# A change to a kernel

A Trainium2 kernel in Tile. Each change is traced through the code before it is run; then its result is given, and at the end why.

## The inputs

From the reference program:

~~~python
D_MODEL = 1024
BATCH = 1
SEQ = 512
DEPTH = 1
D_MIX = D_MODEL
HEAD_DIM = 64
ATTN_HEADS = (D_MIX // 2) // HEAD_DIM
ATTN_DIM = ATTN_HEADS * HEAD_DIM
CONV_DIM = D_MIX - ATTN_DIM
CONV_K = 3
IDX_HEADS = 8
IDX_DIM = 64
IDX_SCALE = (IDX_DIM ** -0.5) * (IDX_HEADS ** -0.5)
TOPK_KEYS_MAX = 256
QUERY_BLOCK = 128
ROPE_THETA = 500000.0
ROPE_DIM = HEAD_DIM // 4
N_EXPERTS = 64
TOP_K_EXPERTS = 8
EXPERT_DIM = 256
SHARED_DIM = 256
ROUTED_SCALE = 2.5
DISPATCH_BLOCK = 128
EPS = 1e-6
IN_SPLITS = (CONV_DIM, CONV_DIM, CONV_DIM, ATTN_DIM, ATTN_DIM, ATTN_DIM,
             IDX_HEADS * IDX_DIM, IDX_DIM, IDX_HEADS)
IN_COLS = sum(IN_SPLITS)
DEPTH_2 = 2
CHUNK = 64
Q_BLOCK = 128
N_MIXERS = 2
N_A = (DEPTH_2 + 1) // 2
N_B = DEPTH_2 // 2
MLA_HEADS = 8
MLA_NOPE = 128
MLA_ROPE = 64
MLA_V = 128
MLA_Q_RANK = 384
MLA_KV_RANK = 256
MLA_IN = MLA_Q_RANK + MLA_KV_RANK + MLA_ROPE
ROPE_THETA_2 = 10000.0
DIFF_HEADS = 8
DIFF_HEAD_DIM = 64
DIFF_V = 2 * DIFF_HEAD_DIM
def setup_inputs(seed=0):
    out = dict(first_inputs(seed))
    for name, value in second_inputs(seed + 1).items():
        if name != "x":
            out[name + "_2"] = value
    return out
def setup_inputs(seed=0):
    import zlib
    import numpy as np
    out = dict(_drawn_inputs(seed))
    spreads = {}
    factors = {'q_norm_g': 8.0,
     'k_norm_g': 8.0,
     'kidx_norm_g': 5.12,
     'mla_g_q_2': 8.0,
     'mla_g_kv_2': 8.0,
     'diff_lam_k1_2': 2.908,
     'diff_lam_q2_2': 56.472,
     'diff_lam_k2_2': 200.0,
     'diff_g_sub_2': 70.75}
    for name, (base, spread) in spreads.items():
        noise = np.random.default_rng([zlib.crc32(name.encode()), seed]).standard_normal(out[name].shape)
        drawn = base * np.exp(spread * noise) if base else spread * noise
        out[name] = __import__('jax').numpy.asarray(drawn.astype(out[name].dtype))
    for name, factor in factors.items():
        out[name] = (out[name] * factor).astype(out[name].dtype)
    return out
~~~

## The kernel

This version passes the check below. Parts that the changes do not touch are left out, as marked.

~~~python
import math
from contextlib import ExitStack, contextmanager
import numpy as np
import concourse.bass as bass
import concourse.tile as tile
from concourse import mybir
from concourse.bass import IndirectOffsetOnAxis
from concourse._compat import with_exitstack
F32 = mybir.dt.float32
F32R = mybir.dt.float32r
BF16 = mybir.dt.bfloat16
I32 = mybir.dt.int32
AF = mybir.ActivationFunctionType
OP = mybir.AluOpType
AX = mybir.AxisListType
PSUM = bass.MemoryType.PSUM
DRAM = bass.MemoryType.DRAM
S = 512
D = 1024
NT = 4
HEADS = 8
NE = 64
CAP = 128
DFF = 2816
ALPHA = 4.0 ** 0.25
LAMBDA_INIT = 0.8 - 0.6 * math.exp(-0.3)
NEG = -1e30
SLOTS = 22
FIX, PAIRS = 2, 16
# ... lines 30 to 39 stand in the diff
CONV_FIRST, FILL = 20, 1.2
def _consts():
    c = {}
    c["ident"] = np.eye(128, dtype=np.float32)
    half = 8
    inv = (np.float32(500000.0) ** (-np.arange(half, dtype=np.float32) / np.float32(half))).astype(np.float32)
    c["invf"] = np.ascontiguousarray(np.broadcast_to(inv, (128, half)))
    invm = (np.float32(10000.0) ** (-np.arange(0, 64, 2, dtype=np.float32) / np.float32(64))).astype(np.float32)
    ang = (np.arange(S, dtype=np.float32)[:, None] * invm[None, :]).astype(np.float32).astype(np.float64)
    cos = np.cos(ang).astype(np.float32)
    sin = np.sin(ang).astype(np.float32)
    tab = np.concatenate([cos, cos, -sin, sin], axis=1)
    c["rope_m"] = np.ascontiguousarray(tab.reshape(NT, 128, 128).transpose(1, 0, 2))
    q = np.arange(128)[:, None]
    j = np.arange(512)[None, :] - 384
    dist = -np.abs(q - j).astype(np.float32)
    chunk = (j // 64) <= (q // 64)
    c["alibi"] = np.where(chunk, dist, np.float32(NEG)).astype(np.float32)
    c["cmask"] = np.where(chunk[:, 384:], np.float32(0), np.float32(NEG)).astype(np.float32)
    c["causal"] = np.where(j[:, 384:] <= q, np.float32(0), np.float32(NEG)).astype(np.float32)
    return c
class _Stream:
    def __init__(self, k, jobs, raw=4, ahead=1):
        self.k, self.jobs = k, jobs
        self.raw, self.ahead = raw, ahead
        self.nd = self.ns = self.ng = 0
        self.rawt, self.hl = {}, {}
        self.order = False
    def _load(self):
        ap = self.jobs[self.nd][0]
        if callable(ap):
            ap = ap()
        t = self.k.slot(F32, "wraw")
        if isinstance(ap, list):
            n, vs = 0, []
            for x in ap:
                v, n = self._part(t, n, x)
                vs.append(v)
            self.rawt[self.nd] = (t, n, vs)
        else:
            v, n = self._part(t, 0, ap)
            self.rawt[self.nd] = (t, n, v)
        self.nd += 1
    def _part(self, t, o, ap):
        shp = list(ap.shape)
        n = 1
        for s in shp[1:]:
            n *= s
        v = t[:shp[0], o:o + n]
        if len(shp) == 3:
            v = v.rearrange("p (a b) -> p a b", b=shp[2])
        elif len(shp) == 4:
            v = v.rearrange("p (a b c) -> p a b c", b=shp[2], c=shp[3])
        if len(shp) == 4:
            for i in range(shp[1]):
                self.k.nc.sync.dma_start(out=v[:, i], in_=ap[:, i])
        else:
            self.k.nc.sync.dma_start(out=v, in_=ap)
        return v, o + n
    def _split(self):
        i = self.ns
        kind = self.jobs[i][1]
        if kind:
            t, n, v = self.rawt.pop(i)
            H, L = self.k.slot(F32R, "wh"), self.k.slot(F32R, "wl")
            self.k.split(H[:, :n], L[:, :n], t[:, :n])
            self.hl[i] = (H, L, n, v)
        self.ns += 1
    def pump(self, freed):
        while self.nd < len(self.jobs) and self.nd < freed + self.raw:
            if callable(self.jobs[self.nd][0]) and not self.order:
                break
            self._load()
    def more(self):
        if self.ns < len(self.jobs):
            if self.ns not in self.rawt:
                self.pump(self.ns)
            self._split()
            self.pump(self.ns)
    def get(self, joint=False):
# ... lines 120 to 156 left out
class _K:
# ... lines 158 to 170 left out
    def slot(self, dt=F32, name="s", shape=None):
        t = self.heap.tile([128, 2048], dt, name=name, tag="h")
        return t
    def ps(self):
        return self.psum.tile([128, 512], F32, name="b", tag="b")
    def sm(self, shape, name, dt=F32, bufs=None):
        return self.small.tile(shape, dt, name=name, bufs=bufs)
# ... lines 178 to 183 left out
    def split(self, H, L, x, scale=None):
        nc = self.nc
        if scale is None:
            nc.scalar.activation(H, x, AF.Copy)
            nc.vector.tensor_tensor(out=L, in0=x, in1=H.bitcast(F32), op=OP.subtract)
        else:
            nc.scalar.activation(H, x, AF.Copy, scale=scale)
            nc.vector.scalar_tensor_tensor(L, x, scale, H.bitcast(F32), op0=OP.mult, op1=OP.subtract)
# ... lines 192 to 198 left out
    def rsqrt(self, v, n, scale, eps, name):
        V = self.nc.vector
        t = self.sm([128, n], "rs_t")
        V.tensor_scalar(t, v, scale, eps, OP.mult, OP.add)
# ... lines 203 to 227 left out
    def trs(self, H, L, srcs, scale=None):
# ... lines 229 to 236 left out
        self.split(H, L, v, scale)
# ... lines 238 to 242 left out
    def proj(self, hT, nk, tiles, n=512, hook=None, w=None):
        ps = [self.ps() for _ in range(NT)]
        for kc0 in tiles:
# ... lines 246 to 248 left out
            for kk in range(wH.shape[1]):
                kc = kc0 + kk
                xH, xL = hT(kc)
                for tt in range(NT):
                    q = slice(tt * 128, tt * 128 + 128)
                    self.mm3(ps[tt][:, :n], (xH[:, q], xL[:, q]), (wH[:, kk], wL[:, kk]), kc == 0, kc == nk - 1)
# ... lines 255 to 271 left out
    def part(self, hT, ps, tt, ws):
        q = slice(tt * 128, tt * 128 + 128)
        ks = [(kc0 + kk, w[0][:, kk], w[1][:, kk]) for kc0, w in ws for kk in range(w[0].shape[1])]
# ... lines 275 to 297 left out
    def chunks(self, name, n):
        t = {}
        def f(kc, cnt=1):
            j = kc // 4
            if j not in t:
                t[j] = [self.slot(F32R, name + x).rearrange("p (a b) -> p a b", b=512) for x in "hl"]
# ... lines 304 to 318 left out
    def tok_tiles(self, name):
        t = [self.slot(F32, name) for _ in range(2)]
# ... lines 321 to 346 left out
        V = self.nc.vector
# ... lines 348 to 351 left out
        V.tensor_tensor(out=A, in0=t[:, :, 0:16], in1=bc(cc), op=OP.mult)
        V.tensor_tensor(out=B[:, :, 0:8], in0=t[:, :, 8:16], in1=bc(ss[:, 0:8]), op=OP.mult)
        V.tensor_tensor(out=B[:, :, 8:16], in0=t[:, :, 0:8], in1=bc(ss[:, 8:16]), op=OP.mult)
        V.tensor_tensor(out=t[:, :, 0:16], in0=A, in1=B, op=OP.add)
    def rope_tables(self):
        nc, V = self.nc, self.nc.vector
# ... lines 358 to 364 left out
        V.tensor_tensor(out=ang, in0=pf[:, :, None].to_broadcast([128, NT, 8]),
                        in1=inv[:, None, :].to_broadcast([128, NT, 8]), op=OP.mult)
# ... lines 367 to 385 left out
        V.tensor_tensor(out=ra, in0=ra, in1=r, op=OP.max)
# ... lines 387 to 396 left out
    def heads_T(self, dst, ps, g=None, scale=None):
        nc, V = self.nc, self.nc.vector
# ... lines 399 to 406 left out
        def put(tt, t):
            H, L = dst(0, 4)
            q = slice(tt * 128, tt * 128 + 128)
            self.trs(H[:, :, q], L[:, :, q], [t[:, c * 128:c * 128 + 128] for c in range(4)], scale)
        for tt in range(NT):
# ... lines 412 to 418 left out
            else:
                nc.scalar.activation(t, ps[tt], AF.Copy)
# ... lines 421 to 428 left out
    def attn_block(self):
        nc, V, a, st = self.nc, self.nc.vector, self.a, self.st
        ccol = self.sm([128, 8], "ccol", bufs=1)
        nc.sync.dma_start(out=ccol, in_=a["c"][0].rearrange("(p k) -> p k", k=8))
        brow = self.slot(F32, "brow")
# ... lines 434 to 440 left out
        g1 = self.slot(F32, "g1")
# ... lines 442 to 452 left out
        junk = self.slot(F32, "junk")
# ... lines 454 to 456 left out
        ab = self.slot(F32, "ab")
        A1, B1 = ab[:, :1024], ab[:, 1024:]
        hT = self.chunks("ht", 8)
        def ada(n):
            ps = self.ps()
            nc.tensor.matmul(ps, ones[0:1, :], brow[0:1, n * 512:n * 512 + 512], start=True, stop=False)
            for j in range(2):
                w = st.get()
                for kk in range(4):
                    kc = 4 * j + kk
                    nc.tensor.matmul(ps, cb[:, kc, :], w[:, kk, :], start=False, stop=kc == 7)
            c = slice((n % 2) * 512, (n % 2) * 512 + 512)
            if n < 2:
                V.tensor_copy(B1[:, c], ps)
                for tt in range(NT):
                    V.tensor_tensor(out=X(tt)[:, c], in0=X(tt)[:, c], in1=B1[:, c], op=OP.add)
                return
            V.scalar_tensor_tensor(A1[:, c], ps, 1.0, g1[:, c], op0=OP.add, op1=OP.mult)
            for tt in range(NT):
                x = X(tt)[:, c]
                V.scalar_tensor_tensor(x, x, r1[:, tt:tt + 1], A1[:, c], op0=OP.mult, op1=OP.mult)
        def turn(n):
            for tt in range(NT):
                H, L = hT(4 * n, 4)
                q = slice(tt * 128, tt * 128 + 128)
                self.trs(H[:, :, q], L[:, :, q],
                         [X(tt)[:, (4 * n + i) * 128:(4 * n + i) * 128 + 128] for i in range(4)])
        ada(2)
        ada(0)
        gain = {}
        for n in ("q_norm_g", "k_norm_g", "kidx_norm_g"):
            gain[n] = self.const.tile([128, 64], F32, name=n)
            self.row(gain[n], a[n], 0, 64)
        wa = st.get()
        ada(3)
        turn(0)
        psq = [self.ps() for _ in range(NT)]
        def first(w, ks):
            for kc in ks:
                xH, xL = hT(kc)
                for tt in range(NT):
                    q = slice(tt * 128, tt * 128 + 128)
                    self.mm3(psq[tt], (xH[:, q], xL[:, q]), (w[0][:, kc % 4], w[1][:, kc % 4]), kc == 0, kc == 7)
        self.rope_tables()
        first(wa, (0, 1))
        ada(1)
        first(wa, (2, 3))
        turn(1)
        caus = self.const.tile([128, 128], F32, name="caus")
        nc.scalar.dma_start(out=caus, in_=a["causal"])
        gcol = {}
        for n, sc in (("q_norm_g", 0.125), ("k_norm_g", 1.0)):
            gcol[n] = self.const.tile([128, 1], F32, name="c" + n)
            for p in (0, 64):
                nc.scalar.dma_start(out=gcol[n][p:p + 64], in_=a[n][0].rearrange("(d o) -> d o", o=1))
                V.memset(gcol[n][p:p + 16], 1.0)
            V.tensor_scalar(gcol[n], gcol[n], sc, None, OP.mult)
        rows = [self.slot(F32, f"row{i}") for i in range(2)]
        self.gate1, self.B2 = rows[0][:, :1024], rows[0][:, 1024:]
        self.A2, self.gate2 = rows[1][:, :1024], rows[1][:, 1024:]
        todo = [8, 9, 6, 7, 4, 5, 10, 11]
        wait = []
        def ada_sum():
            n, t = wait.pop(0)
            ps = self.ps()
            c = slice((n % 4) * 512, (n % 4) * 512 + 512)
            nc.tensor.matmul(ps, ones, t, start=True, stop=True)
            r = rows[(n - 4) // 4][:, c]
            if n in (8, 9):
                V.scalar_tensor_tensor(r, ps, 1.0, r, op0=OP.add, op1=OP.add)
                V.tensor_tensor(out=r, in0=r, in1=self.gate2[:, (n - 8) * 512:(n - 8) * 512 + 512], op=OP.mult)
            else:
                V.tensor_tensor(out=r, in0=r, in1=ps, op=OP.add)
        fed, nf = [], [0]
        def ada_feed():
            fed.append([st.get() for _ in range(2)])
            nf[0] += 1
            if nf[0] == NR:
                self.row(self.gate2, a["norm2_g"], 0, 1024)
                self.row(self.A2, a["b_ada"], 4096, 1024)
            if nf[0] == NR + 1:
                self.row(rows[0], a["b_ada"], 2048, 2048)
            if nf[0] == NF:
                self.row(self.gate2, a["b_ada"], 5120, 1024)
            for _ in range(BU):
                next(aw)
        def ada_work():
            for i, n in enumerate(todo):
# ... lines 545 to 577 stand in the diff
        qiT = self.chunks("qit", 4)
        wb = st.get()
        ada_feed()
        for kc in range(4, 8):
            first(wb, (kc,))
            next(aw)
        self.todo.append(self.heads_T(qiT, psq))
        wH, wL = st.get()
        ada_feed()
        psk = self.ps()
        for kc in range(8):
            self.mm3(psk[:72], (wH[:, kc], wL[:, kc]), hT(kc), kc == 0, kc == 7)
            if kc % 2:
                next(aw)
        kw = self.t2k()[:72]
        nc.scalar.activation(kw, psk[:72], AF.Copy)
        kwt = self.sm([128, NT, 72], "kwt", bufs=1)
        kiT = self.slot(F32R, "kit")
        kiH, kiL = kiT[:, 0:512], kiT[:, 512:1024]
        def ki_post():
            yield
            pst = self.ps()
            for tt in range(NT):
                self.tr(pst[:, tt * 72:tt * 72 + 72], kw[:, tt * 128:tt * 128 + 128])
            V.tensor_copy(kwt, pst[:, :NT * 72].rearrange("p (t n) -> p t n", n=72))
            sq = self.t2k()[:, :256].rearrange("p (t n) -> p t n", n=64)
            nc.scalar.activation(sq, kwt[:, :, 0:64], AF.Square)
            ssk = self.sm([128, NT], "ssk", bufs=1)
            V.tensor_reduce(ssk, sq, AX.X, OP.add)
            rk = self.rsqrt(ssk, NT, 1.0 / 64, 1e-6, "rk")
            kd = self.t2k().rearrange("p (t n) -> p t n", n=128)
            for tt in range(NT):
                V.scalar_tensor_tensor(kd[:, tt, 0:64], kwt[:, tt, 0:64], rk[:, tt:tt + 1], gain["kidx_norm_g"],
                                       op0=OP.mult, op1=OP.mult)
                self.rope_p(kd[:, tt:tt + 1, 0:64], self.rc[:, tt], self.rs[:, tt])
                V.tensor_copy(kd[:, tt, 64:128], kd[:, tt, 0:64])
            yield
            yield
            self.trs(kiH.rearrange("p (a b) -> p a b", b=128), kiL.rearrange("p (a b) -> p a b", b=128),
                     [kd[:, tt] for tt in range(NT)])
            yield self
        self.todo.append(ki_post())
        bias = self.const.tile([128, 1280], F32R, name="selbias")
        boff = [0, 128, 384, 768]
        isc = float(np.float32(64 ** -0.5 * 8 ** -0.5))
        wk = self.slot(F32, "work")
        work = lambda qt: wk[:, (qt - 1) * 512:(qt - 1) * 512 + (qt + 1) * 128]
        def scores():
            for qt in (3, 2, 1):
                nk = (qt + 1) * 128
                w = work(qt)
                q = slice(qt * 128, qt * 128 + 128)
                for h in range(HEADS):
                    r0 = (h % 2) * 64
                    ps = self.ps()
                    QH, QL = qiT(h // 2)
                    self.mm3(ps[:, :nk], (QH[r0:r0 + 64, q], QL[r0:r0 + 64, q]),
                             (kiH[r0:r0 + 64, :nk], kiL[r0:r0 + 64, :nk]), True, True)
                    r = self.t2k()
                    nc.scalar.activation(r[:, :nk], ps[:, :nk], AF.Relu)
                    wi = kwt[:, qt, 64 + h:65 + h]
                    if h == 0:
                        V.tensor_scalar(w, r[:, :nk], wi, None, OP.mult)
                    else:
                        V.scalar_tensor_tensor(w, r[:, :nk], wi, w, op0=OP.mult, op1=OP.add)
                    if h % 4 == 3 and (qt > 1 or h < 7):
                        yield
                    if h == 7 and qt == 3:
                        for _ in range(TP):
                            yield
                V.tensor_scalar(w, w, isc, None, OP.mult)
                V.tensor_tensor(out=w[:, nk - 128:], in0=w[:, nk - 128:], in1=caus, op=OP.add)
        def topk():
            for _ in range(TK):
                yield
            V.tensor_copy(bias[:, 0:128], caus)
            yield from scores()
            for it in range(16):
                m8 = [self.sm([128, 8], "m8", bufs=6) for _ in range(3)]
                for qt in (3, 2, 1):
# ... lines 658 to 671 left out
        st.raw = RQ
        self.todo.insert(0, self.heads_T(qT, self.proj(hT, 8, (0, 4), hook=ada_feed), gain["q_norm_g"], gcol["q_norm_g"]))
        st.raw = RV
# ... lines 675 to 682 left out
        def conv():
            ws = []
            for c in range(4):
                w = lambda k: cw[:, k, c:c + 1]
                for i in range(3):
                    ws = ws or st.get()
                    wH, wL = ws.pop(0)
# ... lines 690 to 694 left out
                    if i == 0:
                        u, y = self.t2k(), self.t2k()
                        nc.scalar.activation(u, ps, AF.Copy)
# ... lines 698 to 711 left out
        while wait:
            ada_sum()
# ... lines 714 to 769 left out
        ws = [st.get() for _ in range(2)]
        st.more()
        self.by_tile(lambda tt: [self.part(mixa, self.ps(), tt, [(0, w)]) for w in ws], done, self.moe_begin(h2T))
# ... lines 773 to 810 left out
        nc, V = self.nc, self.nc.vector
# ... lines 812 to 814 left out
        sm = self.sm([128, 1], "sum", bufs=6)
        nc.scalar.activation(p[:, :nk], ps[:, :nk], AF.Exp, bias=nm, accum_out=sm)
        return p, sm
    def attend(self, heads, logits, value, fill=None, n=0, bufs=3, ready=None):
        V = self.nc.vector
# ... lines 820 to 830 left out
        def E(h, qt):
            if qt == 0:
                pT[h] = [self.slot(F32R, x).rearrange("p (a b) -> p a b", b=512) for x in ("pth", "ptl")]
# ... lines 834 to 905 left out
        nc, V, a, P = self.nc, self.nc.vector, self.a, self.outer
# ... lines 907 to 915 left out
        self.before = P.tile([128, 128], BF16, name="before")
# ... lines 917 to 942 left out
        nc, V = self.nc, self.nc.vector
# ... lines 944 to 952 left out
    def moe_block(self, hT, h2d, x1d):
        nc, V, a, st = self.nc, self.nc.vector, self.a, self.st
# ... lines 955 to 960 left out
        iota_b, pid, before, ident_b, ones = self.iota_b, self.pid, self.before, self.ident_b, self.ones
        rb, tie, evb, slot_row, idc = self.rb, self.tie, self.evb, self.slot_row, self.idc
        ms = self.slot(F32, "ms")
# ... lines 964 to 966 left out
        nc.scalar.activation(rt, self.head[0][2][:NE], AF.Copy)
# ... lines 968 to 1082 left out
        def route():
# ... lines 1084 to 1112 left out
            nc.scalar.activation(MT, psm[:NE], AF.Copy)
# ... lines 1114 to 1150 left out
            gT = self.slot(F32R, "gt")[:NE]
# ... lines 1152 to 1167 left out
        def shared():
# ... lines 1169 to 1173 left out
            t = self.slot(F32R, "sht")
# ... lines 1175 to 1189 left out
        def shared_down():
            wH, wL = st.get()
            sT = self.shT
            sh = self.slot(F32, "sh")
# ... lines 1194 to 1217 left out
        def xpose(x):
            t = self.slot(F32R, "xet")
# ... lines 1220 to 1226 left out
        def up(ps, xT, w, half):
            o = ps.rearrange("p (m n) -> p m n", m=2)
            for kk in range(4):
                kc = 4 * half + kk
                self.mm3(o, (xT[0][:, kc], xT[1][:, kc]), (w[0][:, :, kk], w[1][:, :, kk]), kc == 0, kc == 7)
# ... lines 1232 to 1241 left out
        def down(aT, w, gate, o, rows):
            for n in range(2):
# ... lines 1244 to 1247 left out
                if n:
                    nc.scalar.activation(o[rows, c], ps[rows], AF.Copy, scale=gate[rows])
# ... lines 1250 to 1275 left out
        def overflow():
# ... lines 1277 to 1309 left out
            tmp = self.slot(F32, "ms")[:NE].bitcast(BF16)
            oh = tmp[:, 0:NB4 * W].rearrange("p (a b) -> p a b", b=W)
            col = tmp[:, 1024:1024 + (NB4 + 2) * 128].rearrange("p (a b) -> p a b", b=128)
            V.tensor_copy(col[:, 0], cn[:, 2:3].to_broadcast([NE, 128]))
            V.tensor_copy(col[:, 1], pid[:NE].to_broadcast([NE, 128]))
            for b in range(NB4):
                V.tensor_scalar(oh[:, b], iota_b[:NE, :W], pl[:, b:b + 1], None, OP.is_equal)
                V.tensor_copy(col[:, 2 + b], base[:, b:b + 1].to_broadcast([NE, 128]))
            for i in range(3):
                for b in range(NB4):
                    nc.tensor.matmul(lst[:, i * W:i * W + W], col[:, i if i < 2 else 2 + b], oh[:, b],
# ... lines 1321 to 1330 left out
        for i, (op, u, m) in enumerate(ops):
# ... lines 1332 to 1362 left out
            else:
# ... lines 1364 to 1367 left out
                if m == 0:
                    outs[u] = []
                    for _ in nb:
                        if not half:
                            t = self.slot(F32, "eo")
# ... lines 1373 to 1381 left out
        with self.tc.For_i(0, nreg) as _:
# ... lines 1383 to 1386 left out
            for i in range(2):
                wv = self.slot(F32, f"ov_{i}")
# ... lines 1389 to 1392 left out
            wv = self.slot(F32, "ov_w2")
# ... lines 1394 to 1426 left out
            H, L = self.slot(F32R, "wh"), self.slot(F32R, "wl")
# ... lines 1428 to 1455 left out
    def ln_rows(self, g, b, l):
        t = self.slot(F32, "lnrow")
# ... lines 1458 to 1465 left out
        V = self.nc.vector
# ... lines 1467 to 1470 left out
        V.scalar_tensor_tensor(y, y, r, b, op0=OP.mult, op1=OP.add)
# ... lines 1472 to 1494 left out
        V = self.nc.vector
# ... lines 1496 to 1499 left out
    def out_proj(self, mix, X, rows, out, early):
        V = self.nc.vector
# ... lines 1502 to 1505 left out
        ws = [self.st.get() for _ in range(2)]
        self.by_tile(lambda tt: [self.part(mix, self.ps(), tt, [(4, w)]) for w in ws], done, [early] if early else ())
    def rope_f(self, t, tab):
        V = self.nc.vector
# ... lines 1510 to 1512 left out
        V.tensor_tensor(out=A[:, :, 0:32], in0=t[:, :, 32:64], in1=bc(tab[:, 64:96]), op=OP.mult)
        V.tensor_tensor(out=A[:, :, 32:64], in0=t[:, :, 0:32], in1=bc(tab[:, 96:128]), op=OP.mult)
        V.tensor_tensor(out=t, in0=t, in1=bc(tab[:, 0:64]), op=OP.mult)
        V.tensor_tensor(out=t, in0=t, in1=A, op=OP.add)
# ... lines 1517 to 1527 left out
    def mla_consts(self):
        nc, a = self.nc, self.a
        gq = self.slot(F32, "gq")
# ... lines 1531 to 1537 left out
    def mla_block(self, prep, xT, xd, out, early):
        nc, V, a, st = self.nc, self.nc.vector, self.a, self.st
# ... lines 1540 to 1543 left out
        ck = self.slot(F32R, "ck").rearrange("p (a b) -> p a b", b=512)
# ... lines 1545 to 1550 left out
        scale = 192.0 ** -0.5
# ... lines 1552 to 1597 left out
        def project(hp):
            qd, kd, vd = [self.slot(F32R, n) for n in ("qd", "kd", "vd")]
            wq, wk = st.get()
            for j in range(2):
# ... lines 1602 to 1604 left out
                self.split(qd[:, j * 512:j * 512 + 512], qd[:, 1024 + j * 512:1536 + j * 512], p, scale)
# ... lines 1606 to 1623 left out
        def rotate(tt, ps):
            t = self.t2k()
            nc.scalar.activation(t, ps, AF.Copy)
# ... lines 1627 to 1631 left out
            self.trs(H[:, :, q], L[:, :, q], [t[:, c * 128:c * 128 + 128] for c in range(4)], scale)
# ... lines 1633 to 1693 left out
    def ffn_block(self, l, X, xT, out, early):
        nc, V, a, st = self.nc, self.nc.vector, self.a, self.st
# ... lines 1696 to 1698 left out
        for half, (f0, f1) in enumerate(((0, 6), (6, 11))):
# ... lines 1700 to 1736 left out
            else:
# ... lines 1738 to 1741 left out
                ws = [(kc, st.get()) for kc in ks[:-1]]
                st.ahead = 1
                ws.append((ks[-1], st.get()))
                self.by_tile(lambda tt: [self.part(aT, self.ps(), tt, ws)], done, [early] if early else ())
# ... lines 1746 to 1751 left out
    def diff_block(self, xT, xd, out, early):
        nc, V, a, st = self.nc, self.nc.vector, self.a, self.st
        st.raw, st.ahead = 3, 1
        st.more()
        dc = self.slot(F32, "dc")
# ... lines 1757 to 1762 left out
        dr = self.slot(F32R, "dr")
# ... lines 1764 to 1775 left out
        V.tensor_tensor(out=nl, in0=lam[:, 1:2], in1=lam[:, 0:1], op=OP.subtract)
# ... lines 1777 to 1779 left out
        def project(hp):
            qd, kd, vd = [self.slot(F32R, n) for n in ("qd", "kd", "vd")]
# ... lines 1782 to 1927 left out
~~~

## The check

Each version is built for the chip and then run in the instruction-level simulator with its race detector on. The run must end, and the outputs must be finite and agree with the reference within bounds. A version can fail by a data race, a semaphore race, a deadlock, NaN or inf, wrong values, a read of memory that it has not written, or a refusal by the build. The simulator fills memory that was never written with NaN and refuses most reads of bytes that still belong to an earlier tile. Tile gives a tile its slot at its first write; tiles of one tag take their slots in the order in which the code first writes them, while other ready work may be reordered; a deadlock over slots is found when the kernel is built. The race detector takes semaphore waits and drains, with what follows from them, as order. Queue order serves between TensorE's matmuls and transposes, except in the row-tile case below; on another engine it does not order a compute instruction's write after an earlier compute instruction's read, whatever the distance. It also counts as data races, when nothing orders them, two engines on one PSUM bank and 32-partition quadrant, reads included; two matmuls from different row tiles of one tiling mode into one bank and quadrant; and two Pool instructions in which different Q7 cores both read or both write the same 16 partitions, the cores being counted from each operand's start partition. A wait on an engine's compute instruction covers its earlier compute instructions. Most reads of SBUF or PSUM bytes last written under another tensor's name are refused, padding included.

## Change 1, to the kernel above

~~~diff
--- before.py
+++ after.py
@@ -30,10 +30,9 @@
 CAPS = ((2, 128), (5, 192), (16, 128), (24, 96), (32, 80), (50, 64), (64, 48))
 LR=8; LA=2; MOE_RAW=7
 MORE=(5,6)
-NR=3; RQ=3; RV=2
+NR=2; RQ=3; RV=2
 NF=7
 BU=1
-ADA='aaaaaaaa'
 TC=3; TY=(1, 0, 0)
 TP=4
 TK=6
@@ -545,33 +544,19 @@
                 while not fed:
                     yield
                 ws = fed.pop(0)
-                if len(wait) > 1:
-                    ada_sum()
-                t = self.sm([128, 512], "p", bufs=3)
                 col = lambda j, kk: cs[:, 4 * j + kk:4 * j + kk + 1]
-                if ADA[i] == "d":
-                    for j in range(2):
-                        for kk in range(4):
-                            x, c = ws[j][:, kk], col(j, kk)
-                            if j + kk:
-                                V.scalar_tensor_tensor(t, x, c, t, op0=OP.mult, op1=OP.add)
-                            else:
-                                V.tensor_scalar(t, x, c, None, OP.mult)
-                            if kk % 2:
-                                yield
-                else:
-                    ts = self.slot(F32, "adap")
-                    for j in range(2):
-                        for kk in range(4):
-                            x = ts[:, kk * 512:kk * 512 + 512]
-                            if ADA[i] == "p" or ADA[i] == "h" and kk % 2:
-                                nc.gpsimd.tensor_scalar(x, ws[j][:, kk], col(j, kk), None, OP.mult)
-                            else:
-                                nc.scalar.activation(x, ws[j][:, kk], AF.Copy, scale=col(j, kk))
-                            if j + kk:
-                                nc.gpsimd.tensor_tensor(out=t, in0=x if j or kk > 1 else ts[:, :512], in1=t if j or kk > 1 else x, op=OP.add)
-                            if kk % 2:
-                                yield
+                for j in (1, 0):
+                    for kk in (2, 3, 0, 1):
+                        x = ws[j][:, kk]
+                        nc.scalar.activation(x, x, AF.Copy, scale=col(j, kk))
+                        if kk % 2:
+                            yield
+                    if j and wait:
+                        ada_sum()
+                t = ws[0]
+                for x, y in ((t, ws[1]), (t[:, 0:2], t[:, 2:4]), (t[:, 0], t[:, 1])):
+                    nc.gpsimd.dma_start(out=x, in_=y, accum_op=OP.add)
+                t = t[:, 0]
                 wait.append((n, t))
             yield self
         aw = ada_work()
~~~

### Trace

1. The diff, hunk by hunk.
   - Constants: `NR` goes from 3 to 2, and `ADA` is removed. `NR` sets at which feed `row1` (`A2`, `gate2`) and then `row0` (`gate1`, `B2`), both slots of tag "h", are first written.
   - `ada_work`: the sum under `len(wait) > 1`, the small tile "p" [128,512] (bufs=3) and the heap slot "adap" all go.
   - New: ScalarE scales `ws[j][:, kk]` in place; `ada_sum()` moves to after the `j = 1` half.
   - New: three accumulating DMAs from `nc.gpsimd` fold [128,4,512] twice over, down to [128,512], and `t[:, 0]` of the raw stream tile goes into `wait`.

2. Is `ADA` read again after its removal? Its only printed uses are `ADA[i] == "d"`, `"p"` and `"h"`, and all are in deleted lines. With the string all "a", the passing code took the ScalarE multiply with Pool adds. The left-out lines cannot be searched.

3. Is the arithmetic the same? The eight products are `ws[j][:, kk] * cs[:, 4j+kk]`.
   - First trip: `j=1, kk=2`, column 6. Then columns 7, 4, 5. Then `j=0`: 2, 3, 0, 1. Each of the eight columns occurs once.
   - DMA 1: `t += ws[1]`, so chunk kk holds products kk and 4+kk.
   - DMA 2: `t[:, 0:2] += t[:, 2:4]`, so chunk 0 holds 0, 4, 2, 6 and chunk 1 holds 1, 5, 3, 7.
   - DMA 3: `t[:, 0] += t[:, 1]` holds all eight.
   
   The sum is complete and float32 throughout; only its association differs. The ones matmul still takes a [128,512] F32 operand.

4. Are the new operands legal? `activation(x, x, AF.Copy, scale=col(j, kk))` has a [128,1] scale and SBUF in and out at identical addresses, and the deleted call used the same scale form. The DMAs accumulate, which the Trainium skill's page "DMA: Bandwidth & Descriptors" ties to the GpSimd queue, and `nc.gpsimd` issues them. Both sides are F32, so there is no cast. The longest run per partition is 4*512 = 2048 elements, which equals the inline adder's stated maximum on trn2. Sources and destinations are disjoint: chunks 2-3 into 0-1, then 1 into 0. No destination element is named twice in one DMA. PSUM is not touched.

5. Are the three DMAs ordered against each other? The same page warns that two DMAs through one queue are not ordered and that an accumulate reads its destination before writing it. DMA 2 reads chunks 2-3 and rewrites 0-1, all written by DMA 1; DMA 3 overlaps DMA 2 in both ranges. Each pair is a read-after-write or a write-after-write on one tile, and each is a separate instruction traced by Tile. Tile's access history turns such pairs into completion-semaphore waits, so queue order is not being relied on. DMA 1 also follows the eight ScalarE writes through the same tracking. The later `nc.tensor.matmul(ps, ones, t, ...)` reads bytes written by DMA 3 in the same tile, and is likewise traced.

6. Which waits left with the removed code? The Pool adds waited on ScalarE's writes to "adap", and the matmul waited on Pool. The replacements are the DMA's wait on ScalarE and the matmul's wait on the DMA. No explicit semaphore is written by hand on either side.

7. Does the generator keep its pace? Before: a yield at odd `kk`, four per item. Now the order 2, 3, 0, 1 yields after 3 and after 1 for each `j`, again four. The callers' `next(aw)` counts remain valid.

8. Is a row ready before `ada_sum` reads it? `ada_feed` appends, increments `nf[0]`, emits the rows, and only then calls `next(aw)`.
   - Item 0 (n=8) runs over nexts 1 to 4. Next 5, in the `wb` loop, emits its DMAs and goes idle, since `fed` is empty.
   - Feed 2 sets `nf[0]` = 2 = `NR`, so `gate2` gets `norm2_g` and `A2` gets `b_ada`. Only then does next 6 pop item 1.
   - Item 1's third step sums n=8, which reads `rows[1][:, 0:512]` and `gate2[:, 0:512]`, both written. With the old 3, these would have been read unwritten; the constant change closes that.
   - n=6 is item 2, summed inside item 3, so `nf[0]` is at least 4; `rows[0]` is loaded at 3.
   - n=10 is item 6, popped at feed 7 or later, after `nf[0] == NF` reloads `gate2`.
   - n=11 is left for `while wait: ada_sum()`.

9. Could the feed 7 overwrite of `gate2` precede the use of `norm2_g` by n=9? That sum now comes in the middle of item 2; previously it came at the start of item 3. The use moves earlier in trace order, so the distance to feed 7 grows.

10. Do the heap slots still suffice? Before, an active item held `ws[0]`, `ws[1]` and "adap": three slots. Now its first half holds `ws[0]`, `ws[1]` and the previous item's `ws[0]`: three, then two after the mid-item sum. Idle, the count is one where it was zero. At a feed, that extra one stands while new loads are issued, where "adap" used to come just afterwards, so that peak is equal. `NR` brings `row1` forward from feed 3 to feed 2 and `row0` from feed 4 to feed 3: one more slot during each of those intervals. The full occupancy against `SLOTS = 22` depends on left-out lines and on `raw`, so the total cannot be formed. A deadlock is possible here but not shown.

11. Is PSUM strained? `ada_sum` still takes one bank, fills it with one matmul and evacuates it with VectorE in the same call. It moves by a few yields and is never held across one. The small pool gains no tile, so it cannot overflow through this change.

12. Weighing. No certain fault appears: the arithmetic is complete, the rows precede their sums, and the operands meet the stated rules. The riskiest access is the accumulating chain on the raw tile, closed by separate `dma_start` calls that Tile tracks as overlapping accesses. The remaining doubt is slot occupancy around feeds 2 to 4 and in the idle interval, which would show as a deadlock at the build. The forecast is that the version passes.

Verdict before the run: it passes the check (chance of passing: 71 in 100).

### Result

The version passed the check. It also gave the right result on a Trainium2 chip.

## Why change 1 passed

A near version read memory that it had not written, or went out of bounds:

~~~text
RuntimeError: Attempt to read data for sbuf tensor row1_417 (id: 77) accessed memory that's potentially conflicting with
  - x_92 (line 171, id: 12)
~~~

From that version to this one:

~~~diff
--- before.py
+++ after.py
@@ -31,5 +31,5 @@
 LR=8; LA=2; MOE_RAW=7
 MORE=(5,6)
-NR=3; RQ=3; RV=2
+NR=2; RQ=3; RV=2
 NF=7
 BU=1
~~~

The place most easily broken is the first `ada_sum()`, which for n=8 reads `rows[1]` and half of `gate2`. The change runs it one item earlier. Before, `len(wait) > 1` held it until item 2 was popped, which needs feed 3. Now `if j and wait` runs it midway through item 1.

Counted by `next(aw)`: feed 1 gives next 1, and the `wb` loop gives nexts 2 to 5. Feed 2 gives next 6, and the `psk` loop's odd `kc` give 7 to 10. Next 8 performs the sum, before any feed 3. With `NR=2`, `if nf[0] == NR` has already issued the two row loads at feed 2, before next 6.

The near version differs only in `NR=3`, so there the loads come after that read. Its message fits: the read of `row1_417` met bytes of `x_92`, because `row1` had not had its first write. Likely the reader is `V.scalar_tensor_tensor(r, ps, 1.0, r, ...)`; the message does not name it.

The deciding rule, that most reads of SBUF bytes last written under another tensor's name are refused, is stated under "The check"; the checker's message shows it applied to `row1`. The trigger order comes from the code.

The accumulating DMAs stay sound because each is a separate traced `dma_start`; the Trainium skill's DMA page requires a completion wait between such transfers, and Tile supplies it.

The trace in hindsight. Step 8 decided it: it counted nexts 5 and 6, placed the n=8 sum in item 1's third step (next 8), and said that the old `NR` of 3 would read the rows unwritten, which the near run confirms. The result settles step 10's open doubt: slots suffice and no deadlock is built, though that rested on left-out lines and an unformed total. Step 2's search for other readers of `ADA` was also limited by left-out lines, and the build settles it. Step 5's ordering of the three DMAs is borne out by the simulator's race detector; the chip's right result agrees without proving every timing.

To carry over. When a generator's consumer is moved earlier, count its resumptions against the feed that triggers each first write of what it reads, and check that the trigger constant moved with it.
